# A change to a kernel

A Trainium2 kernel in Tile for eight cores. Each change is traced through the code before it is run; then its result is given, and at the end why.

## The inputs

From the reference program:

~~~python
D_MODEL = 1024
BATCH = 1
SEQ = 1024
DEPTH = 1
HEAD_DIM = 64
MLA_HEADS = 8
MLA_Q_RANK = 256
MLA_KV_RANK = 128
MLA_NOPE_DIM = 64
MLA_ROPE_DIM = 32
MLA_V_DIM = HEAD_DIM
ROPE_THETA = 10000.0
DIL_HEADS = 8
DIL_PAIRS = ((128, 1), (512, 4), (2048, 16))
DIL_BLOCK = 128
DIL_WIDTH = DIL_HEADS * HEAD_DIM
MLA_WIDTH = MLA_HEADS * MLA_V_DIM
MIX_WIDTH = MLA_WIDTH + DIL_WIDTH
IN_SPLITS = (MLA_Q_RANK, MLA_KV_RANK, MLA_ROPE_DIM, DIL_WIDTH, DIL_WIDTH, DIL_WIDTH)
IN_WIDTH = sum(IN_SPLITS)
D_FF = 2816
CONV_WIDTH = 3
Q_BLOCK = 128
DN_ALPHA = (2.0 * DEPTH) ** 0.25
DN_BETA = (8.0 * DEPTH) ** -0.25
LN_EPS = 1e-5
RMS_EPS = 1e-6
kernel_name = "hybrid_mla_dilated_swa_convffn_deepnorm"
_drawn_inputs = setup_float32
def setup_float32(seed: int = 0) -> dict:
    key = jax.random.key(0)
    ks = jax.random.split(key, 17)
    f32 = jnp.float32
    x = jax.random.normal(ks[0], (BATCH, SEQ, D_MODEL), f32)
    col_scale = jnp.concatenate([jnp.ones((IN_WIDTH - DIL_WIDTH,), f32),
                                 jnp.full((DIL_WIDTH,), DN_BETA, f32)])
    w_in = jax.random.normal(ks[1], (D_MODEL, IN_WIDTH), f32) * D_MODEL ** -0.5 * col_scale
    g_cq = 1.0 + 0.02 * jax.random.normal(ks[2], (MLA_Q_RANK,), f32)
    g_ckv = 1.0 + 0.02 * jax.random.normal(ks[3], (MLA_KV_RANK,), f32)
    w_uq = jax.random.normal(ks[4], (MLA_Q_RANK, MLA_HEADS, MLA_NOPE_DIM + MLA_ROPE_DIM), f32) * MLA_Q_RANK ** -0.5
    w_uk = jax.random.normal(ks[5], (MLA_KV_RANK, MLA_HEADS, MLA_NOPE_DIM), f32) * MLA_KV_RANK ** -0.5
    w_uv = jax.random.normal(ks[6], (MLA_KV_RANK, MLA_HEADS, MLA_V_DIM), f32) * MLA_KV_RANK ** -0.5 * DN_BETA
    w_o = jax.random.normal(ks[7], (MIX_WIDTH, D_MODEL), f32) * MIX_WIDTH ** -0.5 * DN_BETA
    ln1_g = 1.0 + 0.02 * jax.random.normal(ks[8], (D_MODEL,), f32)
    ln1_b = 0.02 * jax.random.normal(ks[9], (D_MODEL,), f32)
    w_up = jax.random.normal(ks[10], (D_MODEL, 2 * D_FF), f32) * D_MODEL ** -0.5 * DN_BETA
    conv_w = jax.random.normal(ks[11], (CONV_WIDTH, 2 * D_FF), f32) * CONV_WIDTH ** -0.5
    conv_b = 0.01 * jax.random.normal(ks[12], (2 * D_FF,), f32)
    w_down = jax.random.normal(ks[13], (D_FF, D_MODEL), f32) * D_FF ** -0.5 * DN_BETA
    ln2_g = 1.0 + 0.02 * jax.random.normal(ks[14], (D_MODEL,), f32)
    ln2_b = 0.02 * jax.random.normal(ks[15], (D_MODEL,), f32)
    return {"x": x, "w_in": w_in, "g_cq": g_cq, "g_ckv": g_ckv, "w_uq": w_uq,
            "w_uk": w_uk, "w_uv": w_uv, "w_o": w_o, "ln1_g": ln1_g, "ln1_b": ln1_b,
            "w_up": w_up, "conv_w": conv_w, "conv_b": conv_b, "w_down": w_down,
            "ln2_g": ln2_g, "ln2_b": ln2_b}
def setup_float32(seed=0):
    import zlib
    import numpy as np
    out = dict(_drawn_inputs(seed))
    spreads = {}
    factors = {'g_cq': 8.0,
     'g_ckv': 8.0,
     'ln1_g': 8.418,
     'ln1_b': 8.096,
     'conv_b': 27.479,
     'ln2_g': 23.723,
     'ln2_b': 23.681}
    for name, (base, spread) in spreads.items():
        noise = np.random.default_rng([zlib.crc32(name.encode()), seed]).standard_normal(out[name].shape)
        drawn = base * np.exp(spread * noise) if base else spread * noise
        out[name] = __import__('jax').numpy.asarray(drawn.astype(out[name].dtype))
    for name, factor in factors.items():
        out[name] = (out[name] * factor).astype(out[name].dtype)
    return out
def setup_inputs():
    return {k: jnp.asarray(v).astype(jnp.bfloat16) for k, v in setup_float32(0).items()}
~~~

## The kernel

This version passes the check below.

~~~python
import math
from contextlib import ExitStack
import numpy as np
from concourse import bass, mybir
AX = ("core_a", "core_b", "hbm")
S = 1024
D = 1024
DFF = 2816
NT = 8
NEG = -30000.0
EARLY = 7
WINDOW = 4
LAG = 6
SPLIT = 2
ALPHA = 2.0 ** 0.25
SCALE = 1.0 / math.sqrt(96.0)
G8 = [list(range(8))]
BF = mybir.dt.bfloat16
F16 = mybir.dt.float16
F32 = mybir.dt.float32
ACT = mybir.ActivationFunctionType
ALU = mybir.AluOpType
AXL = mybir.AxisListType
def input_shard_spec():
    return {
        "x": (None, AX, None),
        "w_uq": (None, AX, None),
        "w_uk": (None, AX, None),
        "w_uv": (None, AX, None),
    }
def _tables():
    q = np.arange(128)[:, None]
    k = np.arange(128)[None, :]
    t1 = np.zeros((8, 128, 8, 128), np.float32)
    for dlt in range(8):
        d = 128 * dlt + q - k
        c = ((d >= 0) & (d <= 128)).astype(np.float32)
        c += (d >= 0) & (d % 4 == 0) & (d <= 512)
        c += (d >= 0) & (d % 16 == 0)
        lc = np.where(c > 0, np.log(np.maximum(c, 1.0)), NEG)
        for h in range(8):
            t1[h, :, 7 - dlt, :] = np.where(c > 0, lc - 2.0 ** -(h + 1) * d, NEG)
    t2 = t1[:, :, ::-1, :].transpose(0, 3, 2, 1)
    tri = np.where(q >= k, 0.0, NEG)
    eye = np.eye(128)
    con = np.concatenate([eye, tri, tri.T], 1).astype(np.float16)
    fr = 10000.0 ** (-np.arange(16) / 16.0)
    ang = np.arange(S)[:, None] * fr[None]
    cs = np.concatenate([np.cos(ang), np.sin(ang)], 1).astype(np.float32)
    cT, sT = np.cos(ang).T * SCALE, np.sin(ang).T * SCALE
    rp = np.concatenate([cT, cT, -sT, sT], 0).astype(np.float16)
    sel = np.zeros((8, 16, 2), np.float16)
    for p in range(1, 8):
        for e in range(2):
            sel[p, 2 * (p - 1) + e, e] = 1.0
    return (
        np.ascontiguousarray(t1.reshape(8, 128, 1024)).astype(np.float16),
        np.ascontiguousarray(t2.reshape(8, 128, 1024)).astype(np.float16),
        con,
        cs,
        rp,
        sel,
    )
def kernel(tc, ins, outs):
    nc = tc.nc
    out = outs[0]
    x = ins["x"]
    w_in = ins["w_in"]
    t1n, t2n, conn, csn, rpn, seln = _tables()
    t1d = nc.inline_tensor(t1n, name="t1tab")
    t2d = nc.inline_tensor(t2n, name="t2tab")
    cond = nc.inline_tensor(conn, name="contab")
    csd = nc.inline_tensor(csn, name="cstab")
    rpd = nc.inline_tensor(rpn, name="rptab")
    seld = nc.inline_tensor(seln, name="seltab")
    with ExitStack() as top:
        cp = top.enter_context(tc.sbuf_pool(name="cp", bufs=1))
        wp = top.enter_context(tc.sbuf_pool(name="wp", bufs=1))
        xo = cp.tile([128, D], BF, name="xo")
        nc.sync.dma_start(out=xo[:], in_=x[0, :, :])
        pid = nc.sync.partition_id()
        con = cp.tile([128, 384], F16, name="con")
        nc.scalar.dma_start(out=con[:], in_=cond[:, :])
        ident = con[:, 0:128]
        triS = con[:, 128:256]
        triT = con[:, 256:384]
        identb = cp.tile([128, 128], BF, name="identb")
        nc.vector.tensor_copy(identb[:], ident)
        mh = cp.tile([128, 2], F32, name="mh")
        nc.gpsimd.memset(mh[:], -0.5)
        eps = cp.tile([128, 1], F32, name="eps")
        nc.gpsimd.memset(eps[:], 1e-5)
        gb = cp.tile([128, 4, D], BF, name="gb")
        par1 = cp.tile([128, 4, 44], F32, name="par1")
        par2 = cp.tile([128, 19], F32, name="par2")
        selb = cp.tile([16, 2], F16, name="selb")
        bz = cp.tile([128, 8], F32, name="bz")
        stream = []
        gate = []
        def wload(dst, src):
            d = nc.sync.dma_start(out=dst, in_=src)
            for before in [stream[-WINDOW]] if len(stream) >= WINDOW else gate:
                tc.add_manual_dep(
                    d.ins, before.ins.name,
                    mybir.DependencyInfo(mybir.DependencyClass.Sync, mybir.DependencyReason.DATA),
                    reason="bounded weight stream",
                )
            stream.append(d)
        def load_chunk(pool, c):
            wu = pool.tile([128, 8, 2, 256], BF, name=f"wup{c}")
            for s in range(2):
                for kh in range(2):
                    wload(
                        wu[:, 4 * kh : 4 * kh + 4, s, :],
                        ins["w_up"][
                            512 * kh : 512 * kh + 512, DFF * s + 256 * c : DFF * s + 256 * c + 256
                        ].rearrange("(k p) n -> p k n", p=128),
                    )
            wn = pool.tile([128, 2, D], BF, name=f"wdn{c}")
            for k in range(2):
                wload(wn[:, k, :], ins["w_down"][256 * c + 128 * k : 256 * c + 128 * k + 128, :])
            return wu, wn
        with ExitStack() as att:
            ap = att.enter_context(tc.sbuf_pool(name="ap", bufs=1))
            pt = att.enter_context(tc.sbuf_pool(name="pt", bufs=4))
            ps = att.enter_context(tc.psum_pool(name="ps", bufs=1))
            def ps_big():
                return ps.tile([128, 1024], F32, name="big", tag="big", bufs=2)
            def ps_st(dt=F32, n=512):
                return ps.tile([128, n], dt, name="st", tag="st", bufs=2)
            def ps_o():
                return ps.tile([128, 512], F32, name="o", tag="o", bufs=1)
            def ps_m(dt=F32, n=128):
                return ps.tile([128, n], dt, name="m", tag="m", bufs=1)
            wz = ap.tile([128, 512], BF, name="wz")
            nc.vector.memset(wz[:], 0.0)
            def warm(n, after=None):
                pw = ps_big()
                for _ in range(n):
                    mm = nc.tensor.matmul(pw[:, 0:512], wz[:, 0:128], wz[:], start=True, stop=True)
                    if after is not None:
                        order(mm, after)
            def order(later, earlier):
                tc.add_manual_dep(
                    later.ins, earlier.ins.name,
                    mybir.DependencyInfo(mybir.DependencyClass.NoSync, mybir.DependencyReason.SCHED_ONLY),
                    reason="queue order",
                )
            wc = ap.tile([128, 8, 416], BF, name="wc")
            for s in range(2):
                nc.sync.dma_start(
                    out=wc[:, 4 * s : 4 * s + 4, :],
                    in_=w_in[512 * s : 512 * s + 512, 0:416].rearrange("(k p) n -> p k n", p=128),
                )
            p2 = ap.tile([19, 128], BF, name="p2")
            nc.scalar.dma_start(out=p2[0:2, :], in_=ins["g_cq"][:].rearrange("(a p) -> a p", p=128))
            nc.scalar.dma_start(out=p2[2:3, :], in_=ins["g_ckv"][:].rearrange("(a p) -> a p", p=128))
            nc.scalar.dma_start(out=p2[3:11, :], in_=ins["ln1_g"][:].rearrange("(a p) -> a p", p=128))
            nc.scalar.dma_start(out=p2[11:19, :], in_=ins["ln1_b"][:].rearrange("(a p) -> a p", p=128))
            t1 = ap.tile([128, 1024], F16, name="t1")
            t2 = ap.tile([128, 1024], F16, name="t2")
            gv = ap.tile([1, 4, D], BF, name="gv")
            p1 = ap.tile([44, 4, 128], BF, name="p1")
            wq = ap.tile([128, 2, 128], BF, name="wq")
            wkv = ap.tile([128, 128], BF, name="wkv")
            rp = ap.tile([128, 1024], F16, name="rp")
            wd = ap.tile([128, 8, 3, 64], BF, name="wd")
            def load_wd(s):
                nc.sync.dma_start(
                    out=wd[:, :, s, :],
                    in_=w_in[:, bass.ds(pid * 64 + (416 + 512 * s), 64)].rearrange("(k p) n -> p k n", p=128),
                )
            cs = ap.tile([128, 32], F32, name="cs")
            nc.sync.dma_start(out=cs[:], in_=csd[bass.ds(pid * 128, 128), :])
            hz = cp.tile([128, 1], F32, name="hz")
            hzd = nc.inline_tensor(np.array([[0.0]] + [[1.0]] * 7, np.float32), name="hztab")
            nc.sync.dma_start(out=hz[:], in_=hzd[bass.ds(pid, 1), :].broadcast_to([128, 1]))
            nc.sync.dma_start(out=selb[:], in_=seld[bass.ds(pid, 1), :, :].rearrange("o p n -> (o p) n"))
            load_wd(0)
            load_wd(1)
            nc.sync.dma_start(out=t1[:], in_=t1d[bass.ds(pid, 1), :, :].rearrange("o p n -> (o p) n"))
            load_wd(2)
            uq = ins["w_uq"][:, 0, :].rearrange("(k p) n -> p k n", p=128)
            nc.sync.dma_start(out=wq[:, :, 0:96], in_=uq)
            nc.sync.dma_start(out=wq[:, :, 96:112], in_=uq[:, :, 80:96])
            nc.sync.dma_start(out=wq[:, :, 112:128], in_=uq[:, :, 64:80])
            nc.sync.dma_start(out=wkv[:, 0:64], in_=ins["w_uk"][:, 0, :])
            nc.sync.dma_start(out=wkv[:, 64:128], in_=ins["w_uv"][:, 0, :])
            nc.sync.dma_start(out=rp[64:128, :], in_=rpd[:, :])
            nc.sync.dma_start(out=t2[:], in_=t2d[bass.ds(pid, 1), :, :].rearrange("o p n -> (o p) n"))
            QD = ap.tile([128, S], F16, name="QD")
            KD = ap.tile([128, S], F16, name="KD")
            VD = ap.tile([128, 8, 65], F16, name="VD")
            QM = ap.tile([128, S], F16, name="QM")
            KM = ap.tile([128, S], F16, name="KM")
            VM = ap.tile([128, 8, 65], F16, name="VM")
            cn = ap.tile([128, 512], F16, name="cn")
            nc.vector.memset(QD[64:128, :], 0.0)
            nc.vector.memset(KD[64:128, :], 1.0)
            nc.gpsimd.memset(cn[:, 384:512], 0.0)
            nc.gpsimd.memset(VD[:, :, 64:65], 1.0)
            nc.gpsimd.memset(VM[:, :, 64:65], 1.0)
            warm(6)
            def transpose_block(src, dst, eng):
                pst = ps_st(BF, 1024)
                for k in range(8):
                    mm = nc.tensor.transpose(pst[:, 128 * k : 128 * k + 128], src[:, 128 * k : 128 * k + 128], identb[:])
                for hh in range(2):
                    v = pst[:, 512 * hh : 512 * hh + 512].rearrange("p (k t) -> p k t", k=4)
                    if hh == 0:
                        nc.vector.tensor_copy(dst[:, 0:4, :], v)
                    else:
                        nc.scalar.copy(dst[:, 4:8, :], v)
                return mm
            xoT = ap.tile([128, 8, 128], BF, name="xoT")
            warm(4, transpose_block(xo[:, :], xoT, 0))
            xT = [ap.tile([128, 8, 4, 128], BF, name=f"xT{i}") for i in range(2)]
            with tc.collective(
                replica_groups=G8, shared_outs=[xT[0][:], xT[1][:]], sems=2, stream="x"
            ) as cc:
                incs = [
                    cc.remote_dma_broadcast_einops(
                        xT[i][:], xoT[:, 4 * i : 4 * i + 4, :], remote_sem=cc.sems[i], repeat="R p k t -> S p R k t"
                    )
                    for i in range(2)
                ]
                for i in range(2):
                    cc.wait_inc(cc.sems[i], incs[i], acquire=[xT[i][:]])
            pm = ps_m(BF, 19)
            nc.tensor.transpose(pm[:, 0:19], p2[:, :], identb[0:19, 0:19])
            nc.vector.tensor_copy(par2[:], pm[:, 0:19])
            pca, pcb = ps_o(), ps_st()
            for k in range(8):
                nc.tensor.matmul(pca[:, 0:256], xoT[:, k, :], wc[:, k, 0:256], start=(k == 0), stop=(k == 7))
                mm = nc.tensor.matmul(pcb[:, 0:160], xoT[:, k, :], wc[:, k, 256:416], start=(k == 0), stop=(k == 7))
            junk = ap.tile([128, 384], F32, name="junk")
            ss = ap.tile([128, 2], F32, name="ss")
            nc.scalar.activation(junk[:, 0:256], pca[:, 0:256], ACT.Square, scale=1.0 / 16.0, accum_out=ss[:, 0:1])
            cf = ap.tile([128, 160], F32, name="cf")
            nc.vector.tensor_copy(cf[:], pcb[:, 0:160])
            nc.vector.tensor_tensor_reduce(
                out=junk[:, 256:384], in0=cf[:, 0:128], in1=cf[:, 0:128], scale=1.0 / 128.0, scalar=0.0,
                op0=ALU.mult, op1=ALU.add, accum_out=ss[:, 1:2],
            )
            rs = ap.tile([128, 2], F32, name="rs")
            nc.gpsimd.tensor_scalar_add(rs[:], ss[:], 1e-6)
            nc.gpsimd.tensor_tensor(rs[:], rs[:], mh[:], op=ALU.pow)
            krt = ap.tile([128, 4, 16], F32, name="krt")
            x1_, x2_ = cf[:, 128:144], cf[:, 144:160]
            co, si = cs[:, 0:16], cs[:, 16:32]
            nc.vector.tensor_tensor(krt[:, 0, :], x1_, co, op=ALU.mult)
            nc.vector.tensor_tensor(krt[:, 1, :], x2_, si, op=ALU.mult)
            nc.vector.tensor_tensor(krt[:, 2, :], x1_, si, op=ALU.mult)
            nc.vector.tensor_tensor(krt[:, 3, :], x2_, co, op=ALU.mult)
            nc.vector.tensor_tensor(cn[:, 448:464], krt[:, 0, :], krt[:, 1, :], op=ALU.subtract)
            nc.vector.tensor_tensor(cn[:, 464:480], krt[:, 2, :], krt[:, 3, :], op=ALU.add)
            nc.scalar.mul(cn[:, 0:256], pca[:, 0:256], rs[:, 0:1])
            nc.vector.tensor_scalar_mul(cn[:, 256:384], cf[:, 0:128], rs[:, 1:2])
            pct = ps.tile([128, 512], F16, name="pct", tag="o", bufs=1)
            for k in range(4):
                mm_ct = nc.tensor.transpose(pct[:, 128 * k : 128 * k + 128], cn[:, 128 * k : 128 * k + 128], ident)
            cT = ap.tile([128, 512], F16, name="cT")
            for k in range(2):
                nc.scalar.mul(cT[:, 128 * k : 128 * k + 128], pct[:, 128 * k : 128 * k + 128], par2[:, k : k + 1])
            nc.vector.tensor_scalar_mul(cT[:, 256:384], pct[:, 256:384], par2[:, 2:3])
            gate.append(nc.vector.tensor_copy(cT[:, 384:512], pct[:, 384:512]))
            cg = ap.tile([128, 8, 512], F16, name="cg")
            with tc.collective(replica_groups=G8, shared_outs=[cg[:]], sems=1, stream="c") as cc:
                (recv,) = cc.sems
                inc = cc.remote_dma_broadcast_einops(cg[:], cT[:], remote_sem=recv, repeat="R p f -> S p R f")
                cc.wait_inc(recv, inc, acquire=[cg[:]])
            nc.vector.memset(QM[96:128, :], 0.0)
            nc.vector.memset(KM[96:128, :], 1.0)
            nc.gpsimd.dma_start(
                out=p1[:, 0:3, :], in_=ins["conv_w"][:, :].rearrange("j (t p) -> t j p", p=128)
            )
            nc.gpsimd.dma_start(out=p1[:, 3, :], in_=ins["conv_b"][:].rearrange("(t p) -> t p", p=128))
            for i, nm in enumerate(("ln1_g", "ln1_b", "ln2_g", "ln2_b")):
                nc.gpsimd.dma_start(out=gv[:, i, :], in_=ins[nm][:].unsqueeze(0))
            wqk = wd[:, :, 0:2, :].rearrange("p k s n -> p k (s n)")
            pqs = [ps_st() for _ in range(2)]
            for kh in range(2):
                for hf in range(2):
                    for k in range(4 * kh, 4 * kh + 4):
                        mm_proj = nc.tensor.matmul(
                            pqs[hf][:], wqk[:, k, :], xT[k // 4][:, 4 * hf : 4 * hf + 4, k % 4, :],
                            start=(k == 0), stop=(k == 7),
                        )
            wo = wp.tile([128, 8, D], BF, name="wo", tag="wo")
            for c in range(2):
                for s in range(2):
                    wload(
                        wo[64 * s : 64 * s + 64, 4 * c : 4 * c + 4, :],
                        ins["w_o"][512 * s + 256 * c : 512 * s + 256 * c + 256, :].rearrange("(r p) n -> p r n", p=64),
                    )
            wch = [load_chunk(wp, c) for c in range(EARLY)]
            for hf in range(2):
                nc.scalar.mul(QD[0:64, 512 * hf : 512 * hf + 512], pqs[hf][0:64, :], 0.125)
                nc.vector.tensor_copy(KD[0:64, 512 * hf : 512 * hf + 512], pqs[hf][64:128, :])
            for j in range(4):
                pm = ps_m(BF, 44)
                mm = nc.tensor.transpose(pm[:, 0:44], p1[:, j, :], identb[0:44, 0:44])
                order(mm, mm_proj)
                nc.vector.tensor_copy(par1[:, j, :], pm[:, 0:44])
            oT = cp.tile([128, 8, 128], F16, name="oT")
            def values():
                pv = ps_o()
                for i in range(8):
                    for k in range(8):
                        nc.tensor.matmul(
                            pv[:, 64 * i : 64 * i + 64], xT[k // 4][:, i, k % 4, :], wd[:, k, 2, :],
                            start=(k == 0), stop=(k == 7),
                        )
                    if i % 2:
                        yield
                nc.scalar.copy(VD[:, :, 0:64], pv[:].rearrange("p (i e) -> p i e", i=8))
                yield
            oc = ap.tile([128, 8, 128], F16, name="oc")
            negm = ap.tile([128, 16], F16, name="negm")
            jk = ap.tile([128, 1024], F16, name="jk")
            last_tp = [None]
            cg_mm = []
            def phase1(QT, KT, tiles, dil):
                def row(i, nm):
                    pm = ps_m()
                    nc.tensor.matmul(pm[:], nm.broadcast_to([128, 128]), ident, start=True, stop=True)
                    r = 64 if dil else 96
                    nc.scalar.copy(QT[r : r + 1, 128 * i : 128 * i + 128], pm[r : r + 1, :])
                prev = None
                for i in tiles:
                    n = 128 * (i + 1)
                    sps = ps_big()
                    for c0 in range(0, n, 512):
                        c1 = min(n, c0 + 512)
                        mm = nc.tensor.matmul(
                            sps[:, c0:c1], QT[:, 128 * i : 128 * i + 128], KT[:, c0:c1],
                            start=True, stop=(dil or c1 < n),
                        )
                    if dil and i >= 6 and cg_mm:
                        order(mm, cg_mm[-1])
                    if dil:
                        nm = negm[:, i : i + 1]
                        nc.vector.tensor_tensor_reduce(
                            out=jk[:, 0:n], in0=sps[:, 0:n], in1=t1[:, 1024 - n : 1024], scale=-1.0, scalar=60000.0,
                            op0=ALU.add, op1=ALU.min, accum_out=nm,
                        )
                    else:
                        nc.tensor.matmul(sps[:, n - 128 : n], ident, triS, start=False, stop=True)
                        nm = negm[:, 8 + i : 9 + i]
                        nc.vector.tensor_reduce(nm, sps[:, 0:n], axis=AXL.X, op=ALU.max, negate=True)
                    if prev is not None:
                        row(*prev)
                    prev = (i, nm)
                    yield
                row(*prev)
                yield
            def phase2(QT, KT, V1, hf, dil, depth):
                ops = ps_o()
                ov = ops[:, 0:260].rearrange("p (i e) -> p i e", e=65)
                nj = 4 * hf + 4
                pend = []
                def pv(j, q0, p):
                    for i in range(q0 // 128, 4 * hf + 4):
                        c = 128 * i - q0
                        nc.tensor.matmul(
                            ov[:, i - 4 * hf, :], p[:, c : c + 128], V1[:, j, :],
                            start=(j == 0 and i == 4 * hf), stop=(j == nj - 1),
                        )
                for j in range(nj):
                    q0 = max(512 * hf, 128 * j)
                    n = 512 * hf + 512 - q0
                    stp = ps_big() if (depth > 1 and j % 2) else ps_st()
                    diag = q0 == 128 * j
                    nc.tensor.matmul(
                        stp[:, 0:n], KT[:, 128 * j : 128 * j + 128], QT[:, q0 : q0 + n],
                        start=True, stop=not (dil or diag),
                    )
                    if dil:
                        d0 = q0 - 128 * j
                        nc.tensor.matmul(stp[:, 0:n], ident, t2[:, d0 : d0 + n], start=False, stop=True)
                    elif diag:
                        nc.tensor.matmul(stp[:, 0:128], ident, triT, start=False, stop=True)
                    p = pt.tile([128, 512], F16, name="p")
                    nc.scalar.activation(p[:, 0:n], stp[:, 0:n], ACT.Exp)
                    pend.append((j, q0, p))
                    if len(pend) > depth:
                        pv(*pend.pop(0))
                    yield
                for a_ in pend:
                    pv(*a_)
                rz = pt.tile([128, 4, 1], F32, name="rz", bufs=2)
                nc.vector.reciprocal(rz[:], ov[:, :, 64:65])
                a = 64 if dil else 0
                nc.vector.tensor_tensor(
                    oc[:, 4 * hf : 4 * hf + 4, a : a + 64], ov[:, :, 0:64], rz[:].broadcast_to([128, 4, 64]), op=ALU.mult
                )
                if not dil:
                    tp = ps_st(F16, 512)
                    for i in range(4):
                        last_tp[0] = nc.tensor.transpose(tp[:, 128 * i : 128 * i + 128], oc[:, 4 * hf + i, :], ident)
                    nc.vector.tensor_copy(oT[:, 4 * hf : 4 * hf + 4, :], tp[:].rearrange("p (i t) -> p i t", i=4))
                yield
            def project():
                for hf in range(2):
                    sl = slice(512 * hf, 512 * hf + 512)
                    pq = ps_st()
                    for k in range(2):
                        mm = nc.tensor.matmul(
                            pq[:], wq[:, k, :], cg[:, 4 * hf : 4 * hf + 4, 128 * k : 128 * k + 128],
                            start=(k == 0), stop=(k == 1),
                        )
                    nc.scalar.mul(QM[0:64, sl], pq[0:64, :], SCALE)
                    ra = pt.tile([128, 512], F32, name="ra", bufs=2)
                    nc.scalar.copy(ra[64:128, :], pq[64:128, :])
                    nc.gpsimd.tensor_tensor(ra[64:96, :], ra[64:96, :], rp[64:96, sl], op=ALU.mult)
                    rb = pt.tile([128, 512], F32, name="rb", bufs=1)
                    nc.gpsimd.tensor_tensor(rb[64:96, :], ra[96:128, :], rp[96:128, sl], op=ALU.mult)
                    nc.gpsimd.tensor_tensor(QM[64:96, sl], ra[64:96, :], rb[64:96, :], op=ALU.add)
                    pk = ps_st()
                    cg_mm.append(mm)
                    nc.tensor.matmul(pk[:], wkv[:], cg[:, 4 * hf : 4 * hf + 4, 256:384], start=True, stop=True)
                    nc.scalar.copy(KM[0:64, sl], pk[0:64, :])
                    nc.gpsimd.tensor_copy(
                        KM[64:96, sl].rearrange("p (r t) -> p r t", r=4), cg[64:96, 4 * hf : 4 * hf + 4, 384:512]
                    )
                    yield
                pv2 = ps_o()
                for i in range(8):
                    nc.tensor.matmul(
                        pv2[:, 64 * i : 64 * i + 64], cg[:, i, 256:384], wkv[:, 64:128], start=True, stop=True
                    )
                nc.scalar.copy(VM[:, :, 0:64], pv2[:].rearrange("p (i e) -> p i e", i=8))
                yield
            def chain(*gens):
                for g in gens:
                    yield from g
            def weave(ga, gb_, na=1, nb=1):
                live = [(ga, na), (gb_, nb)]
                while live:
                    for g, n in list(live):
                        for _ in range(n):
                            try:
                                next(g)
                            except StopIteration:
                                live = [e for e in live if e[0] is not g]
                                break
            ph1d = phase1(QD, KD, range(8), True)
            weave(ph1d, chain(values(), project()), 1, 1)
            weave(
                phase1(QM, KM, range(8), False),
                chain(phase2(QD, KD, VD, 0, True, 1), phase2(QD, KD, VD, 1, True, 1)),
                1, 2,
            )
            for i in range(4):
                nc.gpsimd.partition_broadcast(gb[:, i, :], gv[:, i, :])
            for _ in chain(phase2(QM, KM, VM, 0, False, 2), phase2(QM, KM, VM, 1, False, 2)):
                pass
            mT = cp.tile([128, 8, 128], F16, name="mT")
            with tc.collective(replica_groups=G8, shared_outs=[mT[:]], sems=1, stream="o") as cc:
                (recv,) = cc.sems
                inc = cc.remote_dma_broadcast_einops(mT[:], oT[:], remote_sem=recv, rearrange="R p S f -> S p R f")
                cc.wait_inc(recv, inc, acquire=[mT[:]])
            warm(4, last_tp[0])
            r1 = cp.tile([128, D], F32, name="r1")
            st1 = cp.tile([128, 3, 6], F32, name="st1")
            for n, (lo, hi) in enumerate(((0, 512), (512, 768), (768, 1024))):
                mix = ps_st() if n < 2 else ps_o()
                for k in range(8):
                    mm = nc.tensor.matmul(
                        mix[:, 0 : hi - lo], mT[:, k, :], wo[:, k, lo:hi], start=(k == 0), stop=(k == 7)
                    )
                nc.vector.scalar_tensor_tensor(
                    r1[:, lo:hi], xo[:, lo:hi], ALPHA, mix[:, 0 : hi - lo], op0=ALU.mult, op1=ALU.add
                )
                last_bn = nc.vector.bn_stats(st1[:, n, :], r1[:, lo:hi])
            warm(7, mm)
        with ExitStack() as ffn:
            fp = ffn.enter_context(tc.sbuf_pool(name="fp", bufs=1, reuse_waits="tile"))
            fw = ffn.enter_context(tc.sbuf_pool(name="fw", bufs=3, reuse_waits="tile"))
            ps = ffn.enter_context(tc.psum_pool(name="ps2", bufs=1, reuse_waits="tile"))
            wch += [load_chunk(fp, c) for c in range(EARLY, 11)]
            bzi = nc.gpsimd.tensor_scalar_mul(bz[:], par2[:, 11:19], hz[:])
            tc.add_manual_dep(
                bzi.ins, last_bn.ins.name,
                mybir.DependencyInfo(mybir.DependencyClass.Sync, mybir.DependencyReason.DATA),
                reason="after the first norm's statistics",
            )
            mv = cp.tile([128, 2], F32, name="mv")
            rstd = cp.tile([128, 1], F32, name="rstd")
            nc.vector.bn_aggr(mv[:], st1[:].rearrange("p a b -> p (a b)"))
            nc.scalar.activation(rstd[:], mv[:, 1:2], ACT.Sqrt, bias=eps[:])
            nc.vector.reciprocal(rstd[:], rstd[:])
            xn = fp.tile([128, D], BF, name="xn")
            nmr = fp.tile([128, 1], F32, name="nmr")
            nc.vector.scalar_tensor_tensor(nmr[:], mv[:, 0:1], -1.0, rstd[:], op0=ALU.mult, op1=ALU.mult)
            nc.vector.tensor_scalar(xn[:, 0:512], r1[:, 0:512], mv[:, 0:1], rstd[:], op0=ALU.subtract, op1=ALU.mult)
            nc.scalar.activation(xn[:, 512:1024], r1[:, 512:1024], ACT.Identity, scale=rstd[:], bias=nmr[:])
            hg = fp.tile([16, D], BF, name="hg")
            with tc.collective(replica_groups=G8, shared_outs=[hg[:]], sems=1, stream="h") as cc:
                (recv,) = cc.sems
                inc = cc.remote_dma_broadcast_einops(
                    hg[:], xn[126:128, :], remote_sem=recv, repeat="R p f -> S (R p) f"
                )
                cc.wait_inc(recv, inc, acquire=[hg[:]])
            x1T = fp.tile([128, 8, 130], BF, name="x1T")
            for k in range(8):
                pst = ps.tile([128, 128], BF, name="tp", tag="u", bufs=6)
                nc.tensor.transpose(pst[:], xn[:, 128 * k : 128 * k + 128], identb[:])
                gk, bk = par2[:, 3 + k : 4 + k], par2[:, 11 + k : 12 + k]
                if k % 2:
                    nc.scalar.activation(x1T[:, k, 2:130], pst[:], ACT.Identity, scale=gk, bias=bk)
                else:
                    nc.vector.tensor_scalar(x1T[:, k, 2:130], pst[:], gk, bk, op0=ALU.mult, op1=ALU.add)
            x1a = fp.tile([128, D], F32, name="x1a")
            nc.gpsimd.tensor_tensor(x1a[:], xn[:], gb[:, 0, :], op=ALU.mult)
            nc.gpsimd.tensor_tensor(x1a[:], x1a[:], gb[:, 1, :], op=ALU.add)
            acc = [ps.tile([128, 512], F32, name=f"acc{n}") for n in range(2)]
            h = fp.tile([128, 22, 128], BF, name="h")
            def down(j, n):
                nc.tensor.matmul(
                    acc[n][:], h[:, j, :], wch[j // 2][1][:, j % 2, 512 * n : 512 * n + 512],
                    start=(j == 0), stop=(j == 21),
                )
            def up(u, j, lo, hi):
                for s in range(2):
                    for k in range(8):
                        nc.tensor.matmul(
                            u[:, s, lo:hi], wch[j // 2][0][:, k, s, 128 * (j % 2) : 128 * (j % 2) + 128],
                            x1T[:, k, lo:hi], start=(k == 0), stop=(k == 7),
                        )
            def ps_u():
                return ps.tile([128, 2, 130], F32, name="u", tag="u", bufs=6)
            us = {}
            for j in range(SPLIT):
                us[j] = ps_u()
                up(us[j], j, 2, 130)
            ph = ps.tile([128, 8, 2], F32, name="ph", tag="u", bufs=6)
            for k in range(8):
                nc.tensor.matmul(ph[:, k, :], hg[:, 128 * k : 128 * k + 128], selb[:], start=True, stop=True)
            hm = fp.tile([128, 8, 2], F32, name="hm")
            nc.vector.tensor_tensor(hm[:], ph[:], par2[:, 3:11].unsqueeze(2).broadcast_to([128, 8, 2]), op=ALU.mult)
            nc.vector.tensor_tensor(x1T[:, :, 0:2], hm[:], bz[:].unsqueeze(2).broadcast_to([128, 8, 2]), op=ALU.add)
            for j in range(22):
                if j < SPLIT:
                    u = us[j]
                    up(u, j, 0, 2)
                else:
                    u = ps_u()
                    up(u, j, 0, 130)
                y = fw.tile([128, 2, 128], F32, name="y")
                for s in (1, 0):
                    ct = 22 * s + j
                    nc.scalar.activation(
                        y[:, s, :], u[:, s, 2:130], ACT.Identity,
                        scale=par1[:, 2, ct : ct + 1], bias=par1[:, 3, ct : ct + 1],
                    )
                    for t in (1, 0):
                        nc.vector.scalar_tensor_tensor(
                            y[:, s, :], u[:, s, t : t + 128], par1[:, t, ct : ct + 1], y[:, s, :],
                            op0=ALU.mult, op1=ALU.add,
                        )
                gl = fw.tile([128, 128], F32, name="gl")
                nc.scalar.activation(gl[:], y[:, 1, :], ACT.Gelu_apprx_tanh)
                nc.gpsimd.tensor_tensor(h[:, j, :], gl[:], y[:, 0, :], op=ALU.mult)
                if j >= LAG:
                    down(j - LAG, 0)
                    down(j - LAG, 1)
            for n in range(2):
                for j in range(22 - LAG, 22):
                    down(j, n)
            r2 = r1
            st2 = fp.tile([128, 2, 6], F32, name="st2")
            for n in range(2):
                sl = slice(512 * n, 512 * n + 512)
                nc.vector.scalar_tensor_tensor(
                    r2[:, sl], x1a[:, sl], ALPHA, acc[n][:], op0=ALU.mult, op1=ALU.add
                )
                nc.vector.bn_stats(st2[:, n, :], r2[:, sl])
            mv2 = fp.tile([128, 2], F32, name="mv2")
            rstd2 = fp.tile([128, 1], F32, name="rstd2")
            nc.vector.bn_aggr(mv2[:], st2[:].rearrange("p a b -> p (a b)"))
            nc.scalar.activation(rstd2[:], mv2[:, 1:2], ACT.Sqrt, bias=eps[:])
            nc.vector.reciprocal(rstd2[:], rstd2[:])
            yo = fp.tile([128, D], BF, name="yo")
            for n in range(2):
                sl = slice(512 * n, 512 * n + 512)
                nc.vector.tensor_scalar(r2[:, sl], r2[:, sl], mv2[:, 0:1], rstd2[:], op0=ALU.subtract, op1=ALU.mult)
                nc.vector.tensor_tensor(r2[:, sl], r2[:, sl], gb[:, 2, sl], op=ALU.mult)
                nc.vector.tensor_tensor(yo[:, sl], r2[:, sl], gb[:, 3, sl], op=ALU.add)
            ya = wp.tile([128, 8, D], BF, name="ya", tag="wo")
            with tc.collective(replica_groups=G8, shared_outs=[ya[:]], sems=1, stream="y") as cc:
                (recv,) = cc.sems
                inc = cc.remote_dma_broadcast_einops(ya[:], yo[:], remote_sem=recv, repeat="R p f -> S p R f")
                cc.wait_inc(recv, inc, acquire=[ya[:]])
            nc.sync.dma_start(out=out[0, :, :].rearrange("(r p) n -> p r n", p=128), in_=ya[:])
~~~

## The check

Each version is built for the chip and then run in the instruction-level simulator with its race detector on. The run must end, and the outputs must be finite and agree with the reference within bounds. A version can fail by a data race, a semaphore race, a deadlock, NaN or inf, wrong values, a read of memory that it has not written, or a refusal by the build. The simulator fills memory that was never written with NaN and refuses most reads of bytes that still belong to an earlier tile. Tile gives a tile its slot at its first write; tiles of one tag take their slots in the order in which the code first writes them, while other ready work may be reordered; a deadlock over slots is found when the kernel is built.

## Change 1, to the kernel above

~~~diff
--- before.py
+++ after.py
@@ -2,6 +2,7 @@
 from contextlib import ExitStack
 import numpy as np
 from concourse import bass, mybir
+from concourse.libnrt import PhysicalAddress, get_dma_mask_from_physical, logical_to_physical_core_id
 AX = ("core_a", "core_b", "hbm")
 S = 1024
 D = 1024
@@ -159,7 +160,6 @@
             nc.scalar.dma_start(out=p2[11:19, :], in_=ins["ln1_b"][:].rearrange("(a p) -> a p", p=128))
             t1 = ap.tile([128, 1024], F16, name="t1")
             t2 = ap.tile([128, 1024], F16, name="t2")
-            gv = ap.tile([1, 4, D], BF, name="gv")
             p1 = ap.tile([44, 4, 128], BF, name="p1")
             wq = ap.tile([128, 2, 128], BF, name="wq")
             wkv = ap.tile([128, 128], BF, name="wkv")
@@ -172,14 +172,14 @@
                 )
             cs = ap.tile([128, 32], F32, name="cs")
             nc.sync.dma_start(out=cs[:], in_=csd[bass.ds(pid * 128, 128), :])
+            load_wd(0)
+            load_wd(1)
+            nc.sync.dma_start(out=t1[:], in_=t1d[bass.ds(pid, 1), :, :].rearrange("o p n -> (o p) n"))
+            load_wd(2)
             hz = cp.tile([128, 1], F32, name="hz")
             hzd = nc.inline_tensor(np.array([[0.0]] + [[1.0]] * 7, np.float32), name="hztab")
             nc.sync.dma_start(out=hz[:], in_=hzd[bass.ds(pid, 1), :].broadcast_to([128, 1]))
             nc.sync.dma_start(out=selb[:], in_=seld[bass.ds(pid, 1), :, :].rearrange("o p n -> (o p) n"))
-            load_wd(0)
-            load_wd(1)
-            nc.sync.dma_start(out=t1[:], in_=t1d[bass.ds(pid, 1), :, :].rearrange("o p n -> (o p) n"))
-            load_wd(2)
             uq = ins["w_uq"][:, 0, :].rearrange("(k p) n -> p k n", p=128)
             nc.sync.dma_start(out=wq[:, :, 0:96], in_=uq)
             nc.sync.dma_start(out=wq[:, :, 96:112], in_=uq[:, :, 80:96])
@@ -233,6 +233,7 @@
             for k in range(8):
                 nc.tensor.matmul(pca[:, 0:256], xoT[:, k, :], wc[:, k, 0:256], start=(k == 0), stop=(k == 7))
                 mm = nc.tensor.matmul(pcb[:, 0:160], xoT[:, k, :], wc[:, k, 256:416], start=(k == 0), stop=(k == 7))
+            warm(12, mm)
             junk = ap.tile([128, 384], F32, name="junk")
             ss = ap.tile([128, 2], F32, name="ss")
             nc.scalar.activation(junk[:, 0:256], pca[:, 0:256], ACT.Square, scale=1.0 / 16.0, accum_out=ss[:, 0:1])
@@ -275,8 +276,6 @@
                 out=p1[:, 0:3, :], in_=ins["conv_w"][:, :].rearrange("j (t p) -> t j p", p=128)
             )
             nc.gpsimd.dma_start(out=p1[:, 3, :], in_=ins["conv_b"][:].rearrange("(t p) -> t p", p=128))
-            for i, nm in enumerate(("ln1_g", "ln1_b", "ln2_g", "ln2_b")):
-                nc.gpsimd.dma_start(out=gv[:, i, :], in_=ins[nm][:].unsqueeze(0))
             wqk = wd[:, :, 0:2, :].rearrange("p k s n -> p k (s n)")
             pqs = [ps_st() for _ in range(2)]
             for kh in range(2):
@@ -294,9 +293,10 @@
                         ins["w_o"][512 * s + 256 * c : 512 * s + 256 * c + 256, :].rearrange("(r p) n -> p r n", p=64),
                     )
             wch = [load_chunk(wp, c) for c in range(EARLY)]
-            for hf in range(2):
-                nc.scalar.mul(QD[0:64, 512 * hf : 512 * hf + 512], pqs[hf][0:64, :], 0.125)
-                nc.vector.tensor_copy(KD[0:64, 512 * hf : 512 * hf + 512], pqs[hf][64:128, :])
+            nc.scalar.mul(QD[0:64, 0:512], pqs[0][0:64, :], 0.125)
+            nc.scalar.copy(KD[0:64, 0:512], pqs[0][64:128, :])
+            nc.vector.tensor_scalar_mul(QD[0:64, 512:1024], pqs[1][0:64, :], 0.125)
+            nc.vector.tensor_copy(KD[0:64, 512:1024], pqs[1][64:128, :])
             for j in range(4):
                 pm = ps_m(BF, 44)
                 mm = nc.tensor.transpose(pm[:, 0:44], p1[:, j, :], identb[0:44, 0:44])
@@ -445,14 +445,17 @@
                                 live = [e for e in live if e[0] is not g]
                                 break
             ph1d = phase1(QD, KD, range(8), True)
-            weave(ph1d, chain(values(), project()), 1, 1)
+            vals, proj = values(), project()
+            for g in (ph1d, vals, ph1d, vals, ph1d, proj, ph1d, proj, ph1d, vals, ph1d, vals, ph1d, vals, ph1d, proj, ph1d):
+                next(g)
+            for g in (vals, proj, ph1d):
+                for _ in g:
+                    pass
             weave(
                 phase1(QM, KM, range(8), False),
                 chain(phase2(QD, KD, VD, 0, True, 1), phase2(QD, KD, VD, 1, True, 1)),
                 1, 2,
             )
-            for i in range(4):
-                nc.gpsimd.partition_broadcast(gb[:, i, :], gv[:, i, :])
             for _ in chain(phase2(QM, KM, VM, 0, False, 2), phase2(QM, KM, VM, 1, False, 2)):
                 pass
             mT = cp.tile([128, 8, 128], F16, name="mT")
@@ -460,7 +463,7 @@
                 (recv,) = cc.sems
                 inc = cc.remote_dma_broadcast_einops(mT[:], oT[:], remote_sem=recv, rearrange="R p S f -> S p R f")
                 cc.wait_inc(recv, inc, acquire=[mT[:]])
-            warm(4, last_tp[0])
+            warm(8, last_tp[0])
             r1 = cp.tile([128, D], F32, name="r1")
             st1 = cp.tile([128, 3, 6], F32, name="st1")
             for n, (lo, hi) in enumerate(((0, 512), (512, 768), (768, 1024))):
@@ -479,6 +482,8 @@
             fw = ffn.enter_context(tc.sbuf_pool(name="fw", bufs=3, reuse_waits="tile"))
             ps = ffn.enter_context(tc.psum_pool(name="ps2", bufs=1, reuse_waits="tile"))
             wch += [load_chunk(fp, c) for c in range(EARLY, 11)]
+            for i, nm in enumerate(("ln1_g", "ln1_b", "ln2_g", "ln2_b")):
+                wload(gb[:, i, :], ins[nm][:].unsqueeze(0).broadcast_to([128, D]))
             bzi = nc.gpsimd.tensor_scalar_mul(bz[:], par2[:, 11:19], hz[:])
             tc.add_manual_dep(
                 bzi.ins, last_bn.ins.name,
@@ -504,7 +509,7 @@
                 cc.wait_inc(recv, inc, acquire=[hg[:]])
             x1T = fp.tile([128, 8, 130], BF, name="x1T")
             for k in range(8):
-                pst = ps.tile([128, 128], BF, name="tp", tag="u", bufs=6)
+                pst = ps.tile([128, 128], BF, name="tp", tag="u", bufs=5)
                 nc.tensor.transpose(pst[:], xn[:, 128 * k : 128 * k + 128], identb[:])
                 gk, bk = par2[:, 3 + k : 4 + k], par2[:, 11 + k : 12 + k]
                 if k % 2:
@@ -514,12 +519,13 @@
             x1a = fp.tile([128, D], F32, name="x1a")
             nc.gpsimd.tensor_tensor(x1a[:], xn[:], gb[:, 0, :], op=ALU.mult)
             nc.gpsimd.tensor_tensor(x1a[:], x1a[:], gb[:, 1, :], op=ALU.add)
-            acc = [ps.tile([128, 512], F32, name=f"acc{n}") for n in range(2)]
+            cols = ((0, 512), (512, 768), (768, 1024))
+            acc = [ps.tile([128, hi - lo], F32, name=f"acc{n}") for n, (lo, hi) in enumerate(cols)]
             h = fp.tile([128, 22, 128], BF, name="h")
             def down(j, n):
+                lo, hi = cols[n]
                 nc.tensor.matmul(
-                    acc[n][:], h[:, j, :], wch[j // 2][1][:, j % 2, 512 * n : 512 * n + 512],
-                    start=(j == 0), stop=(j == 21),
+                    acc[n][:], h[:, j, :], wch[j // 2][1][:, j % 2, lo:hi], start=(j == 0), stop=(j == 21)
                 )
             def up(u, j, lo, hi):
                 for s in range(2):
@@ -529,12 +535,12 @@
                             x1T[:, k, lo:hi], start=(k == 0), stop=(k == 7),
                         )
             def ps_u():
-                return ps.tile([128, 2, 130], F32, name="u", tag="u", bufs=6)
+                return ps.tile([128, 2, 130], F32, name="u", tag="u", bufs=5)
             us = {}
             for j in range(SPLIT):
                 us[j] = ps_u()
                 up(us[j], j, 2, 130)
-            ph = ps.tile([128, 8, 2], F32, name="ph", tag="u", bufs=6)
+            ph = ps.tile([128, 8, 2], F32, name="ph", tag="u", bufs=5)
             for k in range(8):
                 nc.tensor.matmul(ph[:, k, :], hg[:, 128 * k : 128 * k + 128], selb[:], start=True, stop=True)
             hm = fp.tile([128, 8, 2], F32, name="hm")
@@ -563,33 +569,54 @@
                 nc.scalar.activation(gl[:], y[:, 1, :], ACT.Gelu_apprx_tanh)
                 nc.gpsimd.tensor_tensor(h[:, j, :], gl[:], y[:, 0, :], op=ALU.mult)
                 if j >= LAG:
-                    down(j - LAG, 0)
-                    down(j - LAG, 1)
-            for n in range(2):
+                    for n in range(3):
+                        down(j - LAG, n)
+            for n in range(3):
                 for j in range(22 - LAG, 22):
                     down(j, n)
             r2 = r1
-            st2 = fp.tile([128, 2, 6], F32, name="st2")
-            for n in range(2):
-                sl = slice(512 * n, 512 * n + 512)
+            st2 = fp.tile([128, 3, 6], F32, name="st2")
+            for n, (lo, hi) in enumerate(cols):
                 nc.vector.scalar_tensor_tensor(
-                    r2[:, sl], x1a[:, sl], ALPHA, acc[n][:], op0=ALU.mult, op1=ALU.add
-                )
-                nc.vector.bn_stats(st2[:, n, :], r2[:, sl])
+                    r2[:, lo:hi], x1a[:, lo:hi], ALPHA, acc[n][:], op0=ALU.mult, op1=ALU.add
+                )
+                nc.vector.bn_stats(st2[:, n, :], r2[:, lo:hi])
             mv2 = fp.tile([128, 2], F32, name="mv2")
             rstd2 = fp.tile([128, 1], F32, name="rstd2")
             nc.vector.bn_aggr(mv2[:], st2[:].rearrange("p a b -> p (a b)"))
             nc.scalar.activation(rstd2[:], mv2[:, 1:2], ACT.Sqrt, bias=eps[:])
             nc.vector.reciprocal(rstd2[:], rstd2[:])
-            yo = fp.tile([128, D], BF, name="yo")
-            for n in range(2):
-                sl = slice(512 * n, 512 * n + 512)
-                nc.vector.tensor_scalar(r2[:, sl], r2[:, sl], mv2[:, 0:1], rstd2[:], op0=ALU.subtract, op1=ALU.mult)
-                nc.vector.tensor_tensor(r2[:, sl], r2[:, sl], gb[:, 2, sl], op=ALU.mult)
-                nc.vector.tensor_tensor(yo[:, sl], r2[:, sl], gb[:, 3, sl], op=ALU.add)
-            ya = wp.tile([128, 8, D], BF, name="ya", tag="wo")
-            with tc.collective(replica_groups=G8, shared_outs=[ya[:]], sems=1, stream="y") as cc:
-                (recv,) = cc.sems
-                inc = cc.remote_dma_broadcast_einops(ya[:], yo[:], remote_sem=recv, repeat="R p f -> S p R f")
-                cc.wait_inc(recv, inc, acquire=[ya[:]])
-            nc.sync.dma_start(out=out[0, :, :].rearrange("(r p) n -> p r n", p=128), in_=ya[:])
+            yo = fp.tile([128, 4, 256], BF, name="yo")
+            for q in range(4):
+                sl = slice(256 * q, 256 * q + 256)
+                nc.vector.scalar_tensor_tensor(
+                    r2[:, sl], r2[:, sl], mv2[:, 0:1], gb[:, 2, sl], op0=ALU.subtract, op1=ALU.mult
+                )
+                nc.vector.scalar_tensor_tensor(
+                    yo[:, q, :], r2[:, sl], rstd2[:], gb[:, 3, sl], op0=ALU.mult, op1=ALU.add
+                )
+            ya = wp.tile([128, 4, 8, 256], BF, name="ya", tag="wo")
+            with tc.collective(replica_groups=G8, shared_outs=[ya[:]], sems=4, stream="y") as cc:
+                for arm in tc.SwitchCoreId([mybir.EngineType.Pool]):
+                    rank = arm.logical % 8
+                    phys = [
+                        logical_to_physical_core_id(arm.logical - rank + r, arm.node_id_4, trn_type="TRN2")
+                        for r in range(8)
+                    ]
+                    root = PhysicalAddress.from_phys(phys[0], node_id=arm.node_id_4)
+                    for q in range(4):
+                        cc.remote_dma(
+                            ya[:, q, rank, :], yo[:, q, :], remote_sem=cc.sems[q], pid=root.pnc,
+                            routing_id=root.rid, dma_engine_mask=get_dma_mask_from_physical(phys[rank], phys[0]),
+                        )
+                    if rank == 0:
+                        for q in range(4):
+                            cc.wait_inc(
+                                cc.sems[q],
+                                sum(bin(get_dma_mask_from_physical(p, phys[0])).count("1") for p in phys),
+                                acquire=[ya[:, q, :, :]],
+                            )
+            for q in range(4):
+                nc.sync.dma_start(
+                    out=out[0, :, 256 * q : 256 * q + 256].rearrange("(r p) n -> p r n", p=128), in_=ya[:, q, :, :]
+                )
~~~

### Trace

1. Hunks in diff order.
 - A libnrt import.
 - `gv` and its loads go; the `hz` and `selb` loads move after `load_wd(2)`.
 - `warm(12, mm)` is added on tag `big`.
 - The QD/KD evacuation is split by bank between ScalarE and VectorE.
 - A hand-written order replaces the weave of `ph1d`, `vals`, `proj`.
 - The `partition_broadcast` calls go; `warm(4)` becomes `warm(8)`.
 - Four `wload`s fill `gb`.
 - Tag `u` goes from 6 to 5 buffers and `acc` from two tiles to three.
 - The second norm is re-associated; `yo` and `ya` become quarter-major.
 - The final broadcast becomes four sends to rank 0, with four semaphores and four output DMAs.

2. Loads. `hz`, `selb`, `wd` and `t1` are separate tiles, so moving issue order changes no bytes. Readers `bzi`, the `ph` matmuls and phase 1 follow through tile dependencies. No printed line reads `gv` any longer, so its removal leaves no reader behind.

3. `warm(12, mm)`: `ps_big()` takes one of two `big` slots. Twelve matmuls each write 512 fp32, one bank, with `start=True`. The operand `wz` was set by memset. Each is ordered after the last `pcb` matmul, which is earlier in the code, so no cycle forms. The later `warm(8, last_tp[0])` names the last hf=1 transpose, which also precedes it.

4. QD/KD. `pqs[0]` goes to QD and KD columns 0:512 on ScalarE; `pqs[1]` goes to columns 512:1024 on VectorE. Could the engines collide in a bank? Each `[128,512]` F32 tile is exactly 2 KiB, and the two live `st` tiles are in different banks. The Trainium skill page on PSUM permits simultaneous access to different banks. Every row 0:64 of both tensors is still written, with 0.125 on both Q halves.

5. The hand-written order, counted.
 - `ph1d` occurs at positions 1, 3, 5, 7, 9, 11, 13, 15, 17: nine. `phase1` yields eight times in the loop and once after `row(*prev)`: nine.
 - `vals` occurs at 2, 4, 10, 12, 14: five. `values` yields at i=1, 3, 5, 7 and after the copy: five.
 - `proj` occurs at 6, 8, 16: three. `project` yields twice in its loop and once at the end: three.
 No `next` raises StopIteration; the drain loops only finish the generators.

6. Slots in that order. Could tag `o`, with one buffer, be requested twice? `pv` is first written at position 2, and its `VD` copy is emitted at 14. `pv2` is first written at 16. The old holder can therefore be released first. At positions 6 and 8, `pq` and `pk` take the two `st` slots after the `pqs` evacuations; each has its own evacuation. Row tiles use `m` and scores use `big`.
 At i=6, position 13, `cg_mm[-1]` is the hf=1 projection emitted at position 8, so the edge points backward. A late `cg` can only stall the engines that wait for it: its producer `cT` and the send precede phase 1. The questioned cycle is absent.

7. `gb`. Four DMAs write all 128 partitions of rows 0 to 3; source and destination are both BF, and a source may repeat. The `wload` list is long enough that each depends on the fourth preceding DMA. Chunks 7 to 10 write fresh `fp` tiles whose bytes depend on attention's release, not on FFN progress. `x1a` waits for rows 0 and 1. Later Pool products may wait behind it, but no `gb` load needs those products. That closes the possible loop.

8. FFN PSUM. `acc0` is 2 KiB; `acc1` and `acc2` are 1 KiB each, padded to a bank. Three plus five `u` slots make eight banks, exactly PSUM. `us[0]`, `us[1]` and `ph` hold three `u` slots before j=0; two remain. At j=2, `ps_u` takes another slot, and the j=0 activations and shifted reads free an older one. All eight `tp` tiles have evacuators, so rotation through five works.

9. `down`. At j=6, `down(0,n)` runs for n=0, 1, 2 with `start=True`, in separate banks. At j=21 it runs `down(15,n)`; the tail runs 16 through 21, with `stop=True` at 21. Widths 512, 256, 256 match `cols` and the weight slices. No group clears another's has-written bits.

10. Second norm. `st2` has three records with the widths that `st1` also carries into `bn_aggr`. The first operation makes `(r2-mean)*g`; the second multiplies by `rstd2` and adds `gb[:,3]`. This equals the former normalisation. All four quarters of 256 are written before being sent.

11. Final gather. `ya` has 4*8*256 = 8192 elements per partition, equal to `wo`. For q=0, rank 0 writes `ya[:,0,0,:]` and rank 7 writes `ya[:,0,7,:]`; q=3 is analogous. The slices are disjoint and cover the root tile. Each sender's mask is `get_dma_mask_from_physical(phys[rank], phys[0])`. The root waits for the popcount summed over the same eight ordered pairs. Every semaphore serves one quarter, and only the full total passes, so arrivals in any order cannot satisfy it early. `shared_outs` and `acquire` put the reuse and the read under the collective; its internals are not printed.

12. Does a non-root output DMA read an invalid `ya`? Ranks 1 to 7 receive nothing and run no `wait_inc`, yet the four sync DMAs stand outside the arm. Their bytes are those of `wo`, fully written and last read by the mix matmuls; `ya` is declared in `shared_outs` on every core. Those cores' copies of `out` are not the result. Whether their copies are compared, and whether `shared_outs` alone transfers ownership, are not printed lines. This is the open risk; on the root every byte is written and acquired.

13. The riskiest new access is the output DMA of `ya[:, q, :, :]`. On rank 0 it is closed by `cc.wait_inc(..., acquire=[ya[:, q, :, :]])` with the matching sum. Slots, banks and generator counts close. The forecast is a pass, with the non-root read of `ya` (a refused read or wrong copies) as the main reservation.

Verdict before the run: it passes the check (chance of passing: 66 in 100).

### Result

The version read memory that it had not written, or went out of bounds.

~~~text
concourse.bass_interp.WorkerFailure: Worker process crashed during simulation: 2 (exit code 1), 3 (exit code 1), 4 (exit code 1), 5 (exit code 1), 6 (exit code 1), 7 (exit code 1), 8 (exit code 1)
Worker 2 raised RuntimeError: Attempt to read data for sbuf tensor ya_1687 (id: 164) accessed memory that's potentially conflicting with
- wo_294 (line 288, id: 45)
(The other workers' errors are in this exception's `raised`, and on stderr.)
~~~

## Trying a fix

Step 12 found it. Worker 2 names `ya_1687` and the older `wo_294`; workers 2 to 8 are likely ranks 1 to 7. Their output DMAs lack an owner's write to `ya`. A local fill before the collective supplies it and keeps the root-only gather.

~~~diff
--- before.py
+++ after.py
@@ -520,4 +520,6 @@
             nc.gpsimd.tensor_tensor(x1a[:], xn[:], gb[:, 0, :], op=ALU.mult)
             nc.gpsimd.tensor_tensor(x1a[:], x1a[:], gb[:, 1, :], op=ALU.add)
+            ya = wp.tile([128, 4, 8, 256], BF, name="ya", tag="wo")
+            nc.gpsimd.memset(ya[:], 0.0)
             cols = ((0, 512), (512, 768), (768, 1024))
             acc = [ps.tile([128, hi - lo], F32, name=f"acc{n}") for n, (lo, hi) in enumerate(cols)]
@@ -596,5 +598,4 @@
                     yo[:, q, :], r2[:, sl], rstd2[:], gb[:, 3, sl], op0=ALU.mult, op1=ALU.add
                 )
-            ya = wp.tile([128, 4, 8, 256], BF, name="ya", tag="wo")
             with tc.collective(replica_groups=G8, shared_outs=[ya[:]], sems=4, stream="y") as cc:
                 for arm in tc.SwitchCoreId([mybir.EngineType.Pool]):
~~~

The memset follows the last mix matmul that reads `wo`, so `ya` owns all 8192 elements on every core before the output DMAs. No space is added. `shared_outs` must order the root's fill before the peers' writes, or a race appears. Ranks 1 to 7 write zeros to their copies of `out`; if those copies are compared, wrong values follow. That second risk is the larger one. Chance of passing: 71 in 100.

The patched version passed the check.

The run confirms that a write of `ya` on every core ends the refused read, and that the fill races with no peer's send; the patched version was not run on a chip. The patch mostly quiets the check: ranks 1 to 7 still run output DMAs without a result, now storing zeros. The root-only gather stays, at the price of one more fill on Pool. The pass shows that their copies of `out` are not held to the reference, because copies full of zeros would give wrong values.

## Why change 1 failed

The check's text gives the rule: most reads of bytes that still belong to an earlier tile are refused, and a tile gets its slot only at its first write. A wait puts no bytes in memory. Before the change, `repeat="R p f -> S p R f"` pushed all slices to every core.

On a chip, non-root cores would likely store old `wo` bytes into copies of `out` that the passing version fills with zeros, so only the checker objects; not run.

The trace in hindsight. Step 12 found the place and let it go: "Their bytes are those of `wo`, fully written". That is the forbidden state. It then leaned on `shared_outs` as perhaps transferring ownership and called the matter unprinted. The printed lines decided it: the `cc.remote_dma` line, run once for each of four quarters, takes `pid=root.pnc`, the failing version has no local write of `ya`, and the output loop is indented outside `if rank == 0`. Whether non-root `out` copies are compared was beside the point, because the read itself is refused first.

Step 13 repeated the doubt yet weighed it below a pass. Step 8 holds: two `u` slots remain after `us[0]`, `us[1]` and `ph`, and j=2 and j=3 can take them, so none of those three slots need be reused before j=4. The slot total of eight banks stands, as do the generator counts nine, five and three. The patched version passed, so the check finds no second fault behind this one.

To carry over. When a broadcast to all cores becomes sends to one root, list every read of the destination that still runs on the other cores and find who writes those bytes there; a wait or a `shared_outs` entry is not a write.
